# A change to a kernel

A Trainium2 kernel in raw Bass. Each change is traced through the code before it is run; then its result is given, and at the end why.

## The inputs

From the reference program:

~~~python
D_MODEL = 1024
BATCH = 1
SEQ = 256
DEPTH = 1
N_META = 16
EPS = 1e-6
N_BRANCH = 4
POOL_WINDOWS = (2, 4, 8, 16)
POOL_GROUP = 64
POOL_W = POOL_GROUP * 4
MLA_HEADS = 8
QK_NOPE = 64
QK_ROPE = 32
V_DIM = 64
Q_RANK = 256
KV_RANK = 128
ROPE_THETA = 10000.0
MLA_W = MLA_HEADS * V_DIM
Q_BLOCK = 128
CONF_W = 256
CONF_K = 31
SC_W = 256
SC_K = 3
IN_SPLITS = (POOL_W, POOL_W,
             Q_RANK, KV_RANK, QK_ROPE, MLA_W,
             2 * CONF_W, CONF_W,
             3 * SC_W, SC_W,
             N_BRANCH * D_MODEL)
IN_W = sum(IN_SPLITS)
DEPTH_2 = 2
N_MIXERS = 4
HEAD_DIM = 128
CHUNK = 64
GLA_HEADS = 4
GLA_DK = D_MODEL // 2 // GLA_HEADS
GLA_DV = D_MODEL // GLA_HEADS
GLA_GATE_RANK = 16
GLA_GATE_NORMALIZER = 16.0
GLA_COLS = (GLA_HEADS * GLA_DK, GLA_HEADS * GLA_DK, GLA_HEADS * GLA_DV, GLA_HEADS * GLA_DV, GLA_GATE_RANK)
MOBA_HEADS = D_MODEL // HEAD_DIM
MOBA_BLOCK = 256
MOBA_TOPK = 3
MOBA_QCHUNK = 16
MOBA_COLS = (D_MODEL, D_MODEL, D_MODEL)
def setup_inputs(seed=0):
    out = dict(first_inputs(seed))
    for name, value in second_inputs(seed + 1).items():
        if name != "x":
            out[name + "_2"] = value
    return out
def setup_inputs(seed=0):
    import zlib
    import numpy as np
    out = dict(_drawn_inputs(seed))
    spreads = {}
    factors = {'gate_bias': 8.0,
     'q_norm_g': 8.0,
     'kv_norm_g': 7.212,
     'conf_dw_b': 4.417,
     'conf_ln_g': 9.215,
     'conf_ln_b': 20.518,
     'gla_b_gk_2': 8.0,
     'gla_norm_g_2': 26.012,
     'pool_scale': 6.572}
    for name, (base, spread) in spreads.items():
        noise = np.random.default_rng([zlib.crc32(name.encode()), seed]).standard_normal(out[name].shape)
        drawn = base * np.exp(spread * noise) if base else spread * noise
        out[name] = __import__('jax').numpy.asarray(drawn.astype(out[name].dtype))
    for name, factor in factors.items():
        out[name] = (out[name] * factor).astype(out[name].dtype)
    return out
~~~

## The kernel

This version passes the check below. Parts that the changes do not touch are left out, as marked.

~~~python
from contextlib import ExitStack
import numpy as np
import concourse.bass as bass
import concourse.mybir as mybir
F32 = mybir.dt.float32
F32R = mybir.dt.float32r
I32 = mybir.dt.int32
ALU = mybir.AluOpType
ACT = mybir.ActivationFunctionType
AX = mybir.AxisListType
P = 128
ROWS, META, DM = 256, 16, 1024
KEYS = ROWS + META
TILES, KC = ROWS // P, DM // P
# ... lines 15 to 21 left out
CONF_K, SC_K = 31, 3
GLA_H, DK, DV, CH = 4, 128, 256, 64
# ... lines 24 to 79 left out
TURNED = [(0, 0, 4), (0, 4, 4), (1, 0, 2), (1, 2, 2), (1, 4, 4)]
# ... lines 81 to 87 left out
S0, S1 = META + P, META + ROWS
# ... lines 89 to 94 left out
def constants():
# ... lines 96 to 102 left out
    m0 = np.where(k[:, :S0] <= q + META, 0, NEG)
    m1 = np.where(k <= q + META + P, 0, NEG)
# ... lines 105 to 122 left out
class Slot:
    def __init__(self, at, index):
        self.at, self.index = at, index
    def ring(self):
        return self.at % RING
def slots(first, count):
    for j in range(count):
# ... lines 130 to 136 stand in the diff
        def place(name, cols, dt=F32):
            cols = [cols] if isinstance(cols, int) else list(cols)
            t = nc.alloc_sbuf_tensor_at(name, [P] + cols, dt, offset=cursor[0])
            cursor[0] += (int(np.prod(cols)) * 4 + 63) // 64 * 64
            return t
        ring_at = cursor[0]
        staged = place("staged", [RING, SLOT])
        cursor[0] = ring_at
        w_lo = place("w_lo", [RING, SLOT], F32R)
        w_hi = place("w_hi", [RING, SLOT], F32R)
        const = place("const", CONST_N)
        vec_rows = place("vec_rows", P)
# ... lines 149 to 160 stand in the diff
        norm_end = cursor[0]
        cursor[0] = norm_at
        pool_a = place("pool_a", [2, KEYS])
        pool_b = place("pool_b", [2, KEYS])
        pooled = place("pooled", [2, ROWS])
# ... lines 166 to 173 stand in the diff
        stats = place("stats", [2, 4, 6])
        half_pi = place("half_pi", 1)
        neg_max = place("neg_max", [2, 2])
# ... lines 177 to 188 left out
        cursor[0] = conv_at
        u_mla = place("u_mla", [4, ROWS])
        assert cursor[0] == conv_end
        glu = place("glu", [2, KEYS])
        gates_at = cursor[0]
        gates = place("gates", [KC, ROWS])
        gates_end = cursor[0]
        cursor[0] = gates_at
# ... lines 197 to 199 left out
        assert cursor[0] <= gates_end
        cursor[0] = gates_end
# ... lines 202 to 211 left out
        cursor[0] = early
        m = place("m", [KC, ROWS])
# ... lines 214 to 218 left out
        cursor[0] = pool_at
# ... lines 220 to 223 left out
        cursor[0] = max(cursor[0], early_end)
# ... lines 225 to 228 left out
        cursor[0] = sc_at
        u_mla_hi = place("u_mla_hi", [4, ROWS], F32R)
        assert cursor[0] == sc_end
# ... lines 232 to 241 left out
        cursor[0] = mid
        scores = place("scores", [2, S0 + S1])
        probs = place("probs", [2, S0 + S1])
        probsT = place("probsT", [2, 3 * P])
        metaT = place("metaT", [2, ROWS])
        cursor[0] = max(cursor[0], mid_end)
        end1 = cursor[0]
        mixed_at = region + 192
        cursor[0] = mixed_at
        m_hi = place("m_hi", [KC, ROWS], F32R)
        m_lo = place("m_lo", [KC, ROWS], F32R)
        assert cursor[0] <= end_qk
        cursor[0] = mixed_at
        gq = place("gq", [GLA_H, ROWS])
        gk = place("gk", [GLA_H, ROWS])
        la = place("la", [GLA_H, ROWS])
        la_e = place("la_e", [GLA_H, ROWS])
        gla_dead = cursor[0]
        gk_low = place("gk_low", ROWS)
        e_cum = place("e_cum", [GLA_H, ROWS])
        state_at = cursor[0]
        reset = place("reset", [GLA_H, ROWS])
        e_inv = place("e_inv", [GLA_H, ROWS])
        e_end = place("e_end", [GLA_H, ROWS])
        state_end = cursor[0]
        cursor[0] = state_at
        state = place("state", [GLA_H, NCH - 1, DV])
        assert cursor[0] == state_end
        qd = place("qd", [GLA_H, ROWS])
        ki = place("ki", [GLA_H, ROWS])
        ke = place("ke", [GLA_H, ROWS])
        ke_rows = place("ke_rows", [GLA_H * TILES, P])
# ... lines 274 to 279 stand in the diff
        o_lo = place("o_lo", [KC, ROWS], F32R)
        assert cursor[0] <= gla_dead
        cursor[0] = mixed_at
        h_hi = place("h_hi", [FCH, ROWS], F32R)
# ... lines 284 to 290 left out
        cursor[0] = mixed_at
        mo_hi = place("mo_hi", [KC, ROWS], F32R)
        mo_lo = place("mo_lo", [KC, ROWS], F32R)
# ... lines 294 to 303 left out
        assert max(end1, end2, ffn_end, end4) <= nc.sbuf_usable_end, (end1, end2, ffn_end, end4, nc.sbuf_usable_end)
        scratch = y[:].rearrange("p t c -> p (t c)")
        flat_gates = gates[:].rearrange("p c r -> p (c r)")
        m_rows, meta_h = flat_gates[0:META, 0:DM], flat_gates[0:META, DM:2 * DM]
# ... lines 308 to 312 left out
        acc = ctx.enter_context(nc.psum_tensor("acc", [P, 2, 2, 512], F32))
        misc = ctx.enter_context(nc.psum_tensor("misc", [P, 4, 512], F32))
        def sem(name):
            return ctx.enter_context(nc.semaphore(name))
        landed = [sem("landed%d" % i) for i in range(RING)]
        rounded, split, weights_used = sem("rounded"), sem("split"), sem("weights_used")
        evacuated = [sem("evacuated%d" % i) for i in range(2)]
        bank_full = [sem("bank_full%d" % i) for i in range(4)]
        bank_read = [sem("bank_read%d" % i) for i in range(4)]
        dve_chain, act_chain, pool_chain = sem("dve_chain"), sem("act_chain"), sem("pool_chain")
# ... lines 323 to 329 stand in the diff
            "mq_roped", "norm_loaded", "normed0", "normed1", "o_gated", "o_rounded", "o_ssq", "pool_loaded",
            "pool_rounded", "pool_split", "pooled_ready", "pos_loaded", "probs_ready", "q_roped", "q_spread",
            "qd_ready", "rstd0", "sc_ready", "sc_rounded", "sc_split", "sc_u", "ssq0",
            "state_ready", "stored", "swapped_k0", "swapped_k1", "swapped_k2", "swapped_k3", "swapped_q0", "swapped_q1",
# ... lines 334 to 345 left out
        def bank(name):
            return misc[:, BANK[name] % 4, :]
# ... lines 348 to 355 left out
        def slot_done(eng, stage, index):
            eng.wait_ge(weights_used, FIRST[stage] + index + 1)
        block = ctx.enter_context(nc.Block())
        @block.sync
        def _(sp):
            def slot_free(sl):
                if sl.at >= RING:
                    sp.wait_ge(weights_used, sl.at + 1 - RING)
            def load(sl, src, cols=None):
# ... lines 365 to 370 left out
                sp.dma_start(dst, src).then_inc(landed[sl.ring()], 16)
# ... lines 372 to 381 left out
            sp.dma_start(x[:, 0, :], d["x"][0, 0:P, :]).then_inc(s["x_loaded"], 16)
            sp.dma_start(m_rows, d["meta_tokens"]).then_inc(s["meta_loaded"], 16)
            sp.dma_start(x[:, 1, :], d["x"][0, P:ROWS, :]).then_inc(s["x1_loaded"], 16)
            sp.dma_start(const[:, 0:2 * P], d["constants"][:, 0:2 * P]).then_inc(s["const_loaded"], 16)
            def vec_row(name, n, loaded):
# ... lines 387 to 389 left out
                sp.dma_start(vec_rows[VEC[name]:VEC[name] + n, :], flat).then_inc(loaded, 16)
            vec_row("pre_norm_g", KC, s["g_loaded"])
            w_in = d["w_in"][0]
            def z_slots(lo, hi):
                for sl in slots(lo, hi - lo):
                    load(sl, k_half(w_in, sl.at % 2, Z_BLOCKS[sl.at // 2][1]))
# ... lines 396 to 399 left out
            sp.dma_start(const[:, 2 * P:], d["constants"][:, 2 * P:]).then_inc(s["tables_loaded"], 16)
            ukv = d["w_ukv"][0].rearrange("p (h e) -> p h e", h=HEADS)
            for i in range(2):
                sp.dma_start(w_ukv[:, i * HEADS * NOPE:(i + 1) * HEADS * NOPE].rearrange("p (h e) -> p h e", h=HEADS),
                             ukv[:, :, i * NOPE:(i + 1) * NOPE]).then_inc(s["mla_loaded"], 16)
            sp.dma_start(pos_i, d["positions_2"][0].partition_broadcast(32)).then_inc(s["pos_loaded"], 16)
            z_slots(4, 8)
            sp.wait_ge(s["cleared"], 3)
            for g in range(4):
                r = slice(g % 2 * 64, g % 2 * 64 + 64)
                sp.dma_start(w_pool[r, g // 2, r], d["pool_w"][0, g]).then_inc(s["pool_loaded"], 16)
            z_slots(8, 10)
            for c in range(2):
                uq = d["w_uq"][0][c * P:c * P + P, :].rearrange("p (h e) -> p h e", h=HEADS)
                for i, (c0, e0, e1) in enumerate(((0, NOPE, QK), (HEADS * ROPE, 0, NOPE))):
                    sp.dma_start(w_uq[:, c, c0:c0 + HEADS * (e1 - e0)].rearrange("p (h e) -> p h e", h=HEADS),
# ... lines 416 to 423 stand in the diff
            sp.wait_ge(weights_used, 23)
            sp.dma_start(gain[:], d["post_norm_g"][0].partition_broadcast(P)).then_inc(s["gain_loaded"], 16)
            for before, b in (("sc", "pool"), ("pool", "conf"), ("conf", "mla")):
# ... lines 427 to 429 left out
                    gates_half(b, h)
            for sl in slots(FIRST["y_mla"], 4):
                load(sl, k_half(d["w_out_mla"][0], 0, sl.index * 256))
# ... lines 433 to 438 stand in the diff
            by_columns("gla_k", gla, 512)
            by_rows("gla_v1", gla, 1536)
            by_rows("gla_g", gla, 2048)
# ... lines 442 to 462 left out
            sp.wait_ge(s["x_ready0"], 10)
            sp.dma_start(out[0, 0:P, :], x[:, 0, :]).then_inc(s["stored"], 16)
            for hf in range(2):
                sp.wait_ge(s["x_ready1"], 9 + hf)
                cols = slice(hf * 512, hf * 512 + 512)
                rows = P if hf == 0 else P // 2
                sp.dma_start(out[0, P:P + rows, cols], x[0:rows, 1, cols]).then_inc(s["stored"], 16)
            sp.wait_ge(s["stored"], 64)
        @block.tensor
        def _(pe):
# ... lines 473 to 476 left out
            def ready(sl):
                pe.wait_ge(split, sl.at + 1)
# ... lines 479 to 482 left out
            def t_slot(sl, p, half, mv_hi, mv_lo, kcs=4, last=True, halves=2, first=True):
# ... lines 484 to 486 left out
                lo = w_lo[:, sl.ring(), :].rearrange("p (c n) -> p c n", c=4)
                for b in range(halves):
                    for c in range(kcs):
                        cols = slice(b * P, b * P + P)
                        mm = exact(acc[:, p, b, 0:n], hi[:, c, cols], lo[:, c, cols],
# ... lines 492 to 501 left out
            def wide_slot(sl, p, half):
                ready(sl)
                hi = w_hi[:, sl.ring(), :].rearrange("p (c n) -> p c n", c=4)
                lo = w_lo[:, sl.ring(), :].rearrange("p (c n) -> p c n", c=4)
                for b in range(2):
                    for c in range(4):
                        k = half * 4 + c
                        cols = slice(b * P, b * P + P)
                        def with_both():
# ... lines 511 to 517 stand in the diff
                        else:
                            with_high()
                            mm = with_both()
                mm.then_inc(weights_used, 1)
# ... lines 522 to 527 left out
            def first_slots(turn):
                for half in range(2):
# ... lines 530 to 532 left out
                    lo = w_lo[:, ring, :].rearrange("p (c n) -> p c n", c=4)
                    def chunk(st, mv, c):
                        k = half * 4 + c
                        for b in range(2):
                            mm = pe.matmul(acc[:, pair("z0"), b, 0:KEYS], st[:, c, b * P:b * P + P], mv[:, k, :],
                                           start=k == 0 and st is hi and mv is x_hi, stop=k == KC - 1 and mv is x_lo)
                        return mm
                    for c in range(4):
                        pe.wait_ge(rounded, half + 1)
                        pe.wait_ge(s["x0_rounded"], half * 4 + c + 1)
                        chunk(hi, x_hi, c)
# ... lines 544 to 546 left out
                    for c in range(4):
                        chunk(lo, x_hi, c)
                    if half == 0:
                        turn(7)
                    for c in range(4):
                        await_read(pe, "x0_%d" % (half * 4 + c))
                        mm = chunk(hi, x_lo, c)
# ... lines 554 to 589 left out
            def n_slots(stage, names, st_hi, st_lo, lo=0, hi=None):
                for i in range(lo, COUNT[stage] if hi is None else hi):
# ... lines 592 to 596 left out
                    for c in range(2):
                        cols = slice(c * 512, c * 512 + 512)
                        for t in range(TILES):
                            rows = slice(t * P, t * P + P)
                            k = q * 2 + c
                            mm = exact(acc[:, pair(name), t, :], st_hi[:, k, rows], st_lo[:, k, rows],
                                         w_hi[:, sl.ring(), cols], w_lo[:, sl.ring(), cols],
                                         start=k == 0, stop=k == KC - 1)
                    mm.then_inc(weights_used, 1)
            def n_product(stage, tag, st_hi, st_lo, chunks_ready):
                names = [stage + "0", stage + "1"]
                def quarter(i, t):
# ... lines 609 to 613 left out
                    for c in range(2):
                        cols = slice(c * 512, c * 512 + 512)
                        k = q * 2 + c
                        mm = exact(acc[:, pair(name), t, :], st_hi[:, k, rows], st_lo[:, k, rows],
                                   w_hi[:, sl.ring(), cols], w_lo[:, sl.ring(), cols], start=k == 0, stop=k == KC - 1)
# ... lines 619 to 634 left out
            def open_bank(name):
                u = BANK[name]
                if u >= 4:
                    pe.wait_ge(bank_read[u % 4], u // 4)
                return misc[:, u % 4, :]
# ... lines 640 to 644 left out
            def turn_rows(tag, u):
                t, lo, n = TURNED[u]
                b = open_bank("%s_%d" % (tag, u))
                pe.wait_ge(s["x_ready%d" % t], 2 * (int(tag[1]) - 1) + lo // 4 + 1)
# ... lines 649 to 660 stand in the diff
            keep_awake(open_bank("x0_0"), 3)
            pe.wait_ge(s["rstd0"], 1)
            keep_awake(open_bank("x0_0"), 1)
            def turn_x0(c):
                if c % 4 == 0:
                    pe.wait_ge(s["normed%d" % (c // 4)], 3)
                b = open_bank("x0_%d" % c)
                cols = slice(c * P, c * P + P)
                pe.transpose(b[:, 0:META], meta_h[:, cols], ident[0:META, 0:META])
                for t in range(TILES):
                    tr = pe.transpose(b[:, META + t * P:META + t * P + P], y[:, t, cols], ident)
# ... lines 672 to 674 left out
            def z(lo, hi, meta=True):
                t_stage(lo, hi - lo, lo // 2, x_hi if meta else xm_hi, x_lo if meta else xm_lo)
            first_slots(turn_x0)
            pe.wait_ge(s["vec_loaded"], 16 * (len(VEC_ROWS) - 1))
            filled(pe.transpose(open_bank("vec")[:, 0:VEC_N], vec_rows[0:VEC_N, :], ident[0:VEC_N, 0:VEC_N]), "vec")
# ... lines 680 to 682 left out
            filled(pe.matmul(open_bank("ssq_kv")[:, 0:KEYS], ones, sq_kv[:], start=True, stop=True), "ssq_kv")
            await_out(pe, "z1")
            b = open_bank("ssq_cq")
# ... lines 686 to 692 left out
            for j in range(3):
                b = open_bank("uq%d" % j)
# ... lines 695 to 699 left out
            for j in range(HEADS // 2):
                filled(pe.matmul(open_bank("kn%d" % j)[:, 0:KEYS], w_ukv[:, 2 * j * NOPE:2 * j * NOPE + P], kv_z[:], start=True, stop=True),
# ... lines 702 to 722 left out
            def y_slot(b, i, u_hi, u_lo):
# ... lines 724 to 726 left out
                lo = w_lo[:, sl.ring(), :].rearrange("p (c n) -> p c n", c=2)
# ... lines 728 to 774 left out
            def mla_heads(j):
# ... lines 776 to 780 left out
                for part in range(3):
                    for i in (2 * j, 2 * j + 1):
# ... lines 783 to 788 left out
                        else:
                            mm = pe.matmul(dst[:, P:ROWS], vt[:, 2, cols], probsT[:, i % 2, ROWS:ROWS + P], start=False, stop=True)
                mm.then_inc(s["heads_done"], 1)
# ... lines 792 to 807 left out
            def y_mla(i, first, last):
# ... lines 809 to 813 left out
                lo = w_lo[:, sl.ring(), :].rearrange("p (c n) -> p c n", c=4)
                for c in range(first, last):
                    if i == 0:
                        pe.wait_ge(s["u_mla_split"], c + 1)
                    for b in range(2):
                        cols = slice(b * P, b * P + P)
                        mm = exact(acc[:, pair("y_mla%d" % i), b, 0:ROWS], hi[:, c, cols], lo[:, c, cols],
# ... lines 821 to 829 left out
            y_mla(2, 0, 4)
            y_mla(3, 0, 4)
            n_product("w_o", "x1", m_hi, m_lo, lambda q: pe.wait_ge(s["m_split"], q + 1))
            n_first("gla_v0", "gla_v0", "x1")
# ... lines 834 to 839 stand in the diff
                for i in range(2):
                    c = 2 * j + i
                    mm = pe.matmul(b[:, i * ROWS:(i + 1) * ROWS], w_gk[96:P, c * DK:(c + 1) * DK], gk_low[96:P, :],
                                   start=True, stop=True)
                filled(mm, "la%d" % j)
            t_stage(FIRST["gla_k"], 4, OUT["gla_k0"], xt_hi, xt_lo)
            n_slots("gla_v1", ["gla_v1"], xt_hi, xt_lo)
            pe.wait_ge(s["qd_ready"], 1)
            pe.wait_ge(s["ki_ready"], 1)
            for j in range(2):
                b = open_bank("sg%d" % j)
# ... lines 851 to 858 left out
            for j in range(2):
                b = open_bank("ke%d" % j)
# ... lines 861 to 864 left out
            n_slots("gla_g", ["gla_g0", "gla_g1"], xt_hi, xt_lo, 0, 2)
# ... lines 866 to 869 left out
            def updates(heads):
                for hd in heads:
                    even, odd = open_bank("upd%da" % hd), open_bank("upd%db" % hd)
                    for n in range(NCH - 1):
                        b = (even, odd)[n % 2]
                        part = slice(n % 2 * CH, n % 2 * CH + CH)
                        mm = pe.matmul(b[:, n // 2 * DV:n // 2 * DV + DV], ke_rows[part, hd * TILES + n // 2, :],
                                       gv[part, n // 2, hd * DV:(hd + 1) * DV], start=True, stop=True)
# ... lines 878 to 881 left out
            n_slots("gla_g", ["gla_g0", "gla_g1"], xt_hi, xt_lo, 2, 3)
            updates((2, 3))
            n_slots("gla_g", ["gla_g0", "gla_g1"], xt_hi, xt_lo, 3, 4)
            pe.wait_ge(s["intra_ready"], 2)
# ... lines 886 to 923 left out
            def swiglu(layer):
# ... lines 925 to 951 left out
                def down_ready(k):
                    if k % 2 == 0:
                        pe.wait_ge(s["h_split"], layer * FCH // 2 + k // 2 + 1)
# ... lines 955 to 1039 left out
        def _(act):
# ... lines 1041 to 1046 left out
            def round_slots(upto):
                for at in range(begun[0], min(upto, TOTAL)):
                    k = at % RING
                    act.wait_ge(landed[k], (at // RING + 1) * 16)
# ... lines 1051 to 1053 left out
                    nc.scalar.copy(hi, raw).then_inc(rounded, 1)
# ... lines 1055 to 1064 left out
            act.wait_ge(s["cleared"], 1)
            nc.scalar.activation(y[:, 0, :], x[:, 0, :], ACT.Square, accum_out=ssq[:, 0:1])
            act.wait_ge(s["meta_loaded"], 16)
            nc.scalar.activation(meta_h, m_rows, ACT.Square, accum_out=ssq[0:META, 1:2]).then_inc(s["ssq0"], 1)
# ... lines 1069 to 1073 left out
            await_read(act, "vec_g")
# ... lines 1075 to 1081 left out
            for sl in slots(0, COUNT["z"]):
# ... lines 1083 to 1097 left out
                elif what in ("sc_c", "sc_x"):
                    lo = META - SC_K + 1
# ... lines 1100 to 1108 left out
                if what == "sc_gate":
                    act.wait_ge(s["trig_args"], 1)
                    act.wait_ge(s["cleared"], 4)
# ... lines 1112 to 1115 left out
                    nc.scalar.copy(q_rope, bank("uq0")).then_inc(read_sem("uq0"), 1)
# ... lines 1117 to 1122 left out
                    for j in range(HEADS // 2):
                        await_full(act, "kn%d" % j)
                        nc.scalar.copy(kT[0:NOPE, 2 * j, :], bank("kn%d" % j)[0:NOPE, 0:KEYS])
                        nc.scalar.copy(kT[0:NOPE, 2 * j + 1, :], bank("kn%d" % j)[NOPE:P, 0:KEYS]).then_inc(read_sem("kn%d" % j), 1)
                    act.wait_ge(s["cleared"], 5)
                    for i, n in enumerate((META, P, P)):
                        await_full(act, "vt%d" % i)
                        nc.scalar.copy(vt[0:n, i, :], bank("vt%d" % i)[0:n, :]).then_inc(read_sem("vt%d" % i), 1)
                if sl.at == 23:
                    act.wait_ge(s["sc_u"], 1)
                    nc.scalar.copy(u_sc_hi[:], sc_acc[:]).then_inc(s["sc_rounded"], 1)
                if sl.at == 25:
                    await_read(act, "pool")
                    nc.scalar.copy(u_pool_hi[:], pool_gate[:]).then_inc(s["pool_rounded"], 1)
# ... lines 1137 to 1153 left out
            for before, b in (("sc", "pool"), ("pool", "conf")):
                for h in range(2):
                    lead(Slot(FIRST["y_%s%d" % (before, h)], 0))
                    stage = "gate_%s%d" % (b, h)
                    for sl in slots(FIRST[stage], 4):
# ... lines 1159 to 1170 left out
                        if stage == "gate_conf1" and sl.index == 1:
                            act.wait_ge(s["conf_u"], 1)
                            nc.scalar.copy(u_conf_hi[:], conv[:]).then_inc(s["conf_rounded"], 1)
            def mla_probsT(i):
                await_full(act, "pt%d" % i)
                nc.scalar.copy(probsT[:, i % 2, :], bank("pt%d" % i)[:, 0:3 * P]).then_inc(read_sem("pt%d" % i), 1)
                await_full(act, "pm%d" % i)
                nc.scalar.copy(metaT[0:META, i % 2, :], bank("pm%d" % i)[0:META, 0:ROWS]).then_inc(read_sem("pm%d" % i), 1)
            def mla_u_hi(i):
                await_out(act, "heads%d" % i)
                nc.scalar.copy(u_mla_hi[:, i, :], u_mla[:, i, :]).then_inc(s["u_mla_rounded"], 1)
            act.wait_ge(s["meta_cleared"], 1)
            for n in range(HEADS + 2):
                g = n - 1 - n // 5
                lead(Slot(FIRST["y_conf0"] + n, n))
                if n % 5 and g % 2 == 1:
# ... lines 1187 to 1189 left out
                    nc.scalar.activation(gates[:, 2 * b, :], acc[:, pair(name), 0, 0:ROWS], ACT.Identity,
                                         bias=gate_bias("mla", 2 * b))
                    copy_out(gates[:, 2 * b + 1, :], acc[:, pair(name), 1, 0:ROWS], name, ACT.Identity,
# ... lines 1193 to 1211 left out
            for i in range(4):
# ... lines 1213 to 1216 left out
                nc.scalar.copy(halves(m_hi, i), halves(m, i)).then_inc(s["m_rounded"], 1)
            junk = m[:].rearrange("p c r -> p (c r)")
            def squares(t, hf):
                k = 2 * t + hf
                return nc.scalar.activation(junk[:, k * 512:(k + 1) * 512], acc[:, pair("w_o%d" % hf), t, :], ACT.Square,
                                            accum_out=ssq[:, k:k + 1])
            for sl in slots(FIRST["w_o"], 8):
                if sl.index < 6:
                    lead(sl)
            for hf in range(2):
                act.wait_ge(s["tail_part"], PARTS["w_o"] + hf + 1)
                act.wait_ge(s["m_split"], 4)
                squares(0, hf).then_inc(s["wo_ssq"], 1)
            slot_done(act, "w_o", 3)
            squares(1, 0).then_inc(s["wo_ssq"], 1)
            def round_rows(tag, u):
# ... lines 1233 to 1239 stand in the diff
            def after_tail(stage, tag):
                last = FIRST[stage] + COUNT[stage] - 1
                round_rows(tag, 0)
                if stage == "w_o":
                    slot_done(act, "w_o", 7)
# ... lines 1245 to 1251 left out
            def rows_out(dst, name, stage):
                slot_done(act, stage, 3)
                copy_out(dst, acc[:, pair(name), :, :], name)
            after_tail("w_o", "x1")
# ... lines 1256 to 1261 left out
            slot_done(act, "gla_gk", 1)
            copy_out(gk_low[96:P, :], acc[96:P, pair("gla_gk"), 0, 0:ROWS], "gla_gk")
            for sl in slots(FIRST["gla_q"], 4):
                lead(sl)
                if sl.index % 2 == 1:
                    slot_done(act, "gla_q", sl.index)
                    name = "gla_q%d" % (sl.index // 2)
                    copy_out(halves(gq, sl.index // 2), out_t(name), name, scale=float(DK) ** -0.5)
            for sl in slots(FIRST["gla_k"], 4):
                lead(sl)
                if sl.index == 0:
                    for j in range(2):
                        await_full(act, "la%d" % j)
                        for i in range(2):
                            c = 2 * j + i
                            ab = nc.scalar.activation(la_e[:, c, :], bank("la%d" % j)[:, i * ROWS:(i + 1) * ROWS], ACT.Abs,
# ... lines 1278 to 1295 left out
            def round_gated(hf):
                for j in (2 * hf, 2 * hf + 1):
                    await_full(act, "ot%d" % j)
                    nc.scalar.copy(halves(o_hi, j), bank("ot%d" % j).rearrange("p (c r) -> p c r", c=2)).then_inc(s["o_rounded"], 1)
            for sl in slots(FIRST["gla_g"], 8):
                lead(sl)
                if sl.index == 0:
                    act.wait_ge(s["zeroed"], 2)
                    for j in range(2):
# ... lines 1305 to 1307 left out
                        nc.scalar.copy(intra[CH:P, 4 * j:4 * j + 4, CH:P], b[CH:P]).then_inc(read_sem("sg%d" % j), 1)
# ... lines 1309 to 1324 left out
                if sl.index % 4 == 3:
# ... lines 1326 to 1329 left out
                    else:
                        nc.scalar.activation(gg[:, :, 512:768], acc[:, pair("gla_g1"), :, 0:256], ACT.Silu).then_inc(s["gg1_ready"], 1)
# ... lines 1332 to 1336 left out
            def swiglu(layer):
                tag = "gu%d" % layer
                for sl in slots(FIRST[tag], COUNT[tag]):
# ... lines 1340 to 1350 left out
                    if sl.index >= 8 and sl.index % 4 == 1:
                        b = sl.index // 4
                        gate = "gate%d_%d" % (layer, b)
                        if b < LAST_H:
                            await_out(act, gate)
                            nc.scalar.activation(h_gate[:], gate_sum[:], ACT.Silu).then_inc(s["h_gated"], 1)
# ... lines 1357 to 1359 left out
                    if sl.index in (5, 7) or sl.index >= 8 and sl.index % 4 == 3:
                        if b < LAST_H:
                            act.wait_ge(s["hidden_ready"], layer * (FCH // 2 - 1) + b + 1)
                        else:
                            await_out(act, "up%d_%d" % (layer, b))
                        nc.scalar.copy(halves(h_hi, b), hidden[:]).then_inc(s["h_rounded"], 1)
# ... lines 1366 to 1375 left out
            def moba_probsT(i):
                await_full(act, "mt%d" % i)
                nc.scalar.copy(mprobsT[:, i, :], bank("mt%d" % i)[:, 0:P + ROWS]).then_inc(read_sem("mt%d" % i), 1)
# ... lines 1379 to 1419 left out
        def _(dve):
# ... lines 1421 to 1428 left out
            def split_slots(upto):
                for at in range(begun[0], min(upto, TOTAL)):
                    k = at % RING
                    dve.wait_ge(rounded, at + 1)
                    lo, raw, hi = w_lo[:, k, :], staged[:, k, :], w_hi[:, k, :].bitcast(F32)
                    if FIRST["gla_gk"] <= at < FIRST["gla_q"]:
                        lo, raw, hi = gk_columns(lo), gk_columns(raw), gk_columns(hi)
                    nc.vector.tensor_tensor(lo, raw, hi, ALU.subtract).then_inc(split, 1)
# ... lines 1437 to 1439 left out
            def rest(dst, src, hi):
                return nc.vector.tensor_tensor(dst, src, hi.bitcast(F32), ALU.subtract)
# ... lines 1442 to 1484 left out
            def read(ins, name):
                ins.then_inc(read_sem(name), 1)
            dve.wait_ge(s["x1_loaded"], 16)
            dve.wait_ge(s["cleared"], 1)
# ... lines 1489 to 1498 left out
            await_full(dve, "vec_g")
            read(nc.vector.tensor_copy(vec[:, 0:KC], bank("vec_g")[:, 0:KC]), "vec_g")
            await_read(dve, "vec_g")
# ... lines 1502 to 1551 left out
            def conv_taps(lo, hi):
                for j in range(lo, hi):
                    k = CONF_K - 1 - j
                    for c in range(2):
# ... lines 1556 to 1559 left out
                        else:
                            r0 = max(0, j - META)
                            dve.wait_ge(dve_chain, conv_last[c])
                            ins = nc.vector.scalar_tensor_tensor(conv[:, c, r0:], glu[:, c, META + r0 - j:KEYS - j], w,
# ... lines 1564 to 1609 left out
            for sl in slots(0, COUNT["z"]):
# ... lines 1611 to 1623 left out
                if sl.at == 11:
                    dve.wait_ge(s["glu_ready"], 1)
# ... lines 1626 to 1637 left out
                if sl.at == 24:
                    dve.wait_ge(s["sc_rounded"], 1)
                    rest(u_sc_lo[:], sc_acc[:], u_sc_hi[:]).then_inc(s["sc_split"], 1)
# ... lines 1641 to 1685 left out
            for sl in slots(FIRST["gate_sc"], 8):
                lead(sl)
                if sl.index == 0:
                    dve.wait_ge(s["pool_rounded"], 1)
                    rest(u_pool_lo[:], pool_gate[:], u_pool_hi[:]).then_inc(s["pool_split"], 1)
# ... lines 1691 to 1693 left out
            for before, b in (("sc", "pool"), ("pool", "conf")):
                for h in range(2):
# ... lines 1696 to 1700 left out
                    for sl in slots(FIRST[stage], 4):
# ... lines 1702 to 1710 left out
                        if stage == "gate_conf1" and sl.index == 2:
                            dve.wait_ge(s["conf_rounded"], 1)
                            rest(u_conf_lo[:], conv[:], u_conf_hi[:]).then_inc(s["conf_split"], 1)
# ... lines 1714 to 1727 left out
            def mla_gated(i):
                dve.wait_ge(s["heads_done"], i + 1)
                taken(nc.vector.tensor_tensor(u_mla[:, i, :], acc[:, pair("heads%d" % i), 0, 0:ROWS], mla_gate[:, i, :],
                                              ALU.mult), "heads%d" % i)
            def mla_rest(i):
                dve.wait_ge(s["u_mla_rounded"], i + 1)
                rest(u_mla_lo[:, i, :], u_mla[:, i, :], u_mla_hi[:, i, :]).then_inc(s["u_mla_split"], 1)
# ... lines 1735 to 1750 left out
            for i in range(5):
                if i < 4:
                    dve.wait_ge(s["mla_gates"], i + 1)
                    slot_done(dve, "y_mla", i)
# ... lines 1755 to 1758 left out
                if i >= 1:
                    dve.wait_ge(s["m_rounded"], i)
                    rest(halves(m_lo, i - 1), halves(m, i - 1), halves(m_hi, i - 1)).then_inc(s["m_split"], 1)
                if i < 4:
                    lead(Slot(FIRST["y_mla"] + i, i))
            def post_gain(t, hf):
                name = "w_o%d" % hf
                cols = slice(hf * 512, hf * 512 + 512)
                ins = nc.vector.tensor_tensor(y[:, t, cols], acc[:, pair(name), t, :], gain[:, cols], ALU.mult)
                if t == TILES - 1:
                    taken(ins, name)
                else:
                    count(ins)
            def rest_rows(tag, u):
# ... lines 1773 to 1780 stand in the diff
            for t in range(TILES):
                dve.wait_ge(s["wo_ssq"], 2 * t + 1)
                post_gain(t, 0)
# ... lines 1784 to 1797 left out
            def residual(t, name, hf, counted=False):
                cols = slice(hf * 512, hf * 512 + 512)
                ins = nc.vector.scalar_tensor_tensor(y[:, t, cols], x[:, t, cols], ALPHA, acc[:, pair(name), t, :], ALU.mult, ALU.add)
# ... lines 1801 to 1814 left out
            def norm_tile(k, t):
# ... lines 1816 to 1823 left out
                dve.wait_ge(s["gain_scaled"], k + 2)
# ... lines 1825 to 1910 left out
            def gate_head(hd):
                if hd == 2:
                    dve.wait_ge(s["gg1_ready"], 1)
# ... lines 1914 to 1921 left out
            def states(hd):
# ... lines 1923 to 1925 left out
                nc.vector.tensor_copy(state[:, hd, 0, :], bank(a)[:, 0:DV]).then_inc(s["state_ready"], 1)
# ... lines 1927 to 1974 left out
            def swiglu(layer):
                tag = "gu%d" % layer
                for sl in slots(FIRST[tag], COUNT[tag]):
# ... lines 1978 to 1981 left out
                    if sl.index in (5, 7) or sl.index >= 8 and sl.index % 4 == 3:
# ... lines 1983 to 1990 left out
                        elif wide:
                            dve.wait_ge(s["h_gated"], layer * (LAST_H - 2) + b - 1)
                        else:
                            await_out(dve, "gate%d_%d" % (layer, b))
                        if layer or b:
                            dve.wait_ge(s["h_split"], layer * (FCH // 2) + b)
                        if wide:
                            await_out(dve, up)
                            nc.vector.tensor_tensor(hidden[:], h_gate[:], up_sum[:], ALU.mult).then_inc(s["hidden_ready"], 1)
                        else:
                            taken(nc.vector.tensor_tensor(hidden[:], h_gate[:], out_t(up), ALU.mult), up)
                        dve.wait_ge(s["h_rounded"], layer * (FCH // 2) + b + 1)
                        rest(halves(h_lo, b), hidden[:], halves(h_hi, b)).then_inc(s["h_split"], 1)
# ... lines 2004 to 2025 left out
            def moba_rest(i):
                name = "moba_heads%d" % (i // 2)
                dve.wait_ge(s["mo_rounded"], i + 1)
                rest(halves(mo_lo, i), acc[:, pair(name), i % 2, :].rearrange("p (h r) -> p h r", h=2),
# ... lines 2030 to 2049 left out
        def _(pool):
            chained = [0]
            def link(ins):
                chained[0] += 1
# ... lines 2054 to 2060 stand in the diff
            await_out(pool, "z2")
            src, reach = pool_v, 1
            for g, dst in enumerate((pool_a, pool_b, pool_a, pool_b)):
                w = 2 * reach
                lo = w - 1
                link(nc.gpsimd.tensor_tensor(dst[:, :, lo:], src[:, :, lo:], src[:, :, lo - reach:KEYS - reach], ALU.add))
                r = slice(g % 2 * 64, g % 2 * 64 + 64)
                link(nc.gpsimd.tensor_scalar(pooled[r, g // 2, :], dst[r, g // 2, META:], 1.0 / w, None, ALU.mult))
                ins = nc.gpsimd.tensor_tensor(pooled[r, g // 2, :], pooled[r, g // 2, :], pool_v[r, g // 2, META:], ALU.subtract)
# ... lines 2070 to 2077 left out
            nc.gpsimd.tensor_tensor(glu[:], glu[:], glu_g[:], ALU.mult).then_inc(s["glu_ready"], 1)
            await_out(pool, "z5")
            await_out(pool, "z6")
            lo = META - SC_K + 1
            nc.gpsimd.tensor_tensor(sc_x[:, :, lo:], sc_c[:, :, lo:], sc_x[:, :, lo:], ALU.mult).then_inc(s["sc_ready"], 1)
# ... lines 2083 to 2102 left out
            def scale_gain(loaded, n, factor=ROOT_F):
                pool.wait_ge(loaded, n)
                nc.gpsimd.tensor_scalar(gain[:], gain[:], factor, None, ALU.mult).then_inc(s["gain_scaled"], 1)
            scale_gain(s["gain_loaded"], 16, ROOT_F * DM ** 0.5)
# ... lines 2107 to 2115 stand in the diff
                pool.wait_ge(s["x_ready1"], 2 * k + 2)
                pool.dma_start(gain[:], d["ln_g_2"][k // 2, k % 2].partition_broadcast(P)).then_inc(s["norm_loaded"], 16)
                pool.dma_start(shift[:], d["ln_b_2"][k // 2, k % 2].partition_broadcast(P)).then_inc(s["norm_loaded"], 16)
# ... lines 2119 to 2126 left out
            for c in range(2):
                if c == 1:
                    pool.wait_ge(s["intra_ready"], 1)
                blk = intra[c * CH:c * CH + CH, :, c * CH:c * CH + CH]
                nc.gpsimd.affine_select(out=blk, in_=blk, pattern=[[0, GLA_H * TILES], [1, CH]], compare_op=ALU.is_ge, fill=0.0,
                                        base=0, channel_multiplier=-1).then_inc(s["intra_ready"], 1)
            pool.wait_ge(s["gk_loaded"], 32)
            pool.wait_ge(s["intra_ready"], 2)
            await_out(pool, "gla_g0")
            for t in range(TILES):
                g = gg[:, t, 0:512].rearrange("p (h e) -> p h e", h=2)
                last = nc.gpsimd.tensor_tensor(g, g, head_gain[:].unsqueeze(1).to_broadcast([P, 2, DV]), ALU.mult)
# ... lines 2139 to 2154 left out
_NAMES = ["x", "meta_tokens", "pre_norm_g", "w_in", "gate_bias", "pool_w", "pool_scale", "w_out_pool", "q_norm_g", "w_uq",
          "kv_norm_g", "w_ukv", "w_out_mla", "conf_dw_w", "conf_dw_b", "conf_ln_g", "conf_ln_b", "w_out_conf", "sc_dw_w",
          "w_out_sc", "w_o", "post_norm_g", "positions_2", "gla_w_in_2", "gla_w_gk_2", "gla_b_gk_2", "gla_norm_g_2",
# ... lines 2158 to 2170 left out
~~~

## The check

Each version is built for the chip and then run in the instruction-level simulator with its race detector on. The run must end, and the outputs must be finite and agree with the reference within bounds. A version can fail by a data race, a semaphore race, a deadlock, NaN or inf, wrong values, a read of memory that it has not written, or a refusal by the build. The simulator fills memory that was never written with NaN and refuses most reads of bytes that still belong to an earlier tile.

## Change 1, to the kernel above

~~~diff
--- before.py
+++ after.py
@@ -130,7 +130,7 @@
         yield Slot(first + j, j)
 def lead_of(at):
     return min(LEAD, 3 + at // 2)
-PLANE_PAD = 16
+PITCH = 320
 def hybrid_stack(nc, d, out):
     with ExitStack() as ctx:
         cursor = [(nc.sbuf_base + 63) // 64 * 64]
@@ -149,12 +149,15 @@
         vec = place("vec", P)
         x = place("x", [TILES, DM])
         y = place("y", [TILES, DM])
-        planes = place("x_parts", 2 * KC * KEYS + PLANE_PAD, F32R)
-        x_hi = planes[:, 0:KC * KEYS].rearrange("p (k r) -> p k r", k=KC)
-        x_lo = planes[:, KC * KEYS + PLANE_PAD:].rearrange("p (k r) -> p k r", k=KC)
+        cursor[0] = (cursor[0] + 255) // 256 * 256
+        assert ring_at % 256 == 128
+        planes = place("x_parts", 2 * KC * PITCH, F32R)
+        def plane(at, n):
+            return bass.AP(planes, at, [[2 * KC * PITCH, P], [PITCH, KC], [1, n]])
+        x_hi, x_lo = plane(0, KEYS), plane(KC * PITCH, KEYS)
+        xt_hi, xt_lo = plane(META, ROWS), plane(KC * PITCH + META, ROWS)
         def x_pair(k):
-            high = x_hi[:, k, 0:ROWS]
-            return bass.AP(high.tensor, high.offset, [high.ap[0], [KC * KEYS + PLANE_PAD, 2], high.ap[-1]])
+            return bass.AP(planes, k * PITCH + META, [[2 * KC * PITCH, P], [KC * PITCH, 2], [1, ROWS]])
         norm_at = cursor[0]
         gain = place("gain", DM)
         shift = place("shift", DM)
@@ -166,8 +169,6 @@
         assert cursor[0] <= norm_end
         cursor[0] = norm_end
         trig = place("trig", [2, ROWS])
-        w_gk = place("w_gk", GLA_H * DK)
-        head_gain = place("head_gain", DV)
         ssq = place("ssq", 8)
         rs = place("rs", [3, 8])
         mu_var = place("mu_var", [2, 2])
@@ -274,6 +275,8 @@
         gv = place("gv", [TILES, GLA_H * DV])
         gg = place("gg", [TILES, GLA_H * DV])
         intra = place("intra", [GLA_H * TILES, P])
+        w_gk = place("w_gk", GLA_H * DK)
+        head_gain = place("head_gain", DV)
         end2 = cursor[0]
         cursor[0] = mixed_at
         o_hi = place("o_hi", [KC, ROWS], F32R)
@@ -323,7 +326,7 @@
         s = {n: sem(n) for n in (
             "cleared", "conf_rounded", "conf_sig", "conf_split", "conf_squared", "conf_u", "conf_zn", "const_loaded",
             "conv_done", "cum_ready", "e_ready", "end_ready", "exp_done", "gain_loaded", "gain_scaled", "gg0_ready",
-            "gg1_ready", "gk_loaded", "glu_ready", "h_gated", "h_rounded", "hidden_ready", "h_split", "heads_done", "intra_ready",
+            "gg1_ready", "gk_cleared", "gk_loaded", "glu_ready", "h_gated", "h_rounded", "hidden_ready", "h_split", "heads_done", "intra_ready",
             "k_spread", "ke_ready", "ki_ready", "kr_roped", "kv_normed", "la_abs", "la_log", "m_added", "m_exp",
             "m_heads_done", "m_max", "m_probs", "m_ready", "m_rounded", "m_split", "g_loaded", "max_ready", "meta_cleared",
             "meta_loaded", "mk_roped", "mla_gates", "mla_loaded", "mo_rounded", "mo_split",
@@ -416,8 +419,6 @@
                                  uq[:, :, e0:e1]).then_inc(s["mla_loaded"], 16)
                     z_slots(10 + 2 * (2 * c + i), 12 + 2 * (2 * c + i))
             z_slots(18, COUNT["z"])
-            sp.dma_start(w_gk[P - 16:P, :], d["gla_w_gk_2"][0]).then_inc(s["gk_loaded"], 16)
-            sp.dma_start(head_gain[:], d["gla_norm_g_2"][0].partition_broadcast(P)).then_inc(s["gk_loaded"], 16)
             def gates_half(b, h):
                 by_columns("gate_%s%d" % (b, h), w_in, GATE_COL0 + BRANCH[b] * DM + h * 512)
             by_columns("gate_sc", w_in, GATE_COL0 + BRANCH["sc"] * DM)
@@ -433,6 +434,9 @@
             by_rows("w_o", d["w_o"][0])
             gla = d["gla_w_in_2"][0]
             by_rows("gla_v0", gla, 1024)
+            slot_done(sp, "w_o", 0)
+            sp.dma_start(w_gk[P - 16:P, :], d["gla_w_gk_2"][0]).then_inc(s["gk_loaded"], 16)
+            sp.dma_start(head_gain[:], d["gla_norm_g_2"][0].partition_broadcast(P)).then_inc(s["gk_loaded"], 16)
             for sl in slots(FIRST["gla_gk"], 2):
                 load(sl, k_half(gla, sl.index, 3088 - P, P), cols=P)
             by_columns("gla_q", gla, 0)
@@ -511,7 +515,7 @@
                             return pe.matmul(acc[:, p, b, :].rearrange("p (s n) -> p s n", s=2), hi[:, c, cols],
                                              x_pair(k), start=k == 0, stop=k == KC - 1)
                         def with_high():
-                            return pe.matmul(acc[:, p, b, 0:ROWS], lo[:, c, cols], x_hi[:, k, 0:ROWS], start=False, stop=False)
+                            return pe.matmul(acc[:, p, b, 0:ROWS], lo[:, c, cols], xt_hi[:, k, :], start=False, stop=False)
                         if k == 0:
                             with_both()
                             mm = with_high()
@@ -649,12 +653,11 @@
                 for c in range(n):
                     tr = pe.transpose(b[:, c * P:c * P + P], x[:, t, (lo + c) * P:(lo + c) * P + P], ident)
                 filled(tr, "%s_%d" % (tag, u))
-            xt_hi, xt_lo = x_hi[:, :, 0:ROWS], x_lo[:, :, 0:ROWS]
             xm_hi, xm_lo = x_hi[:, :, META:KEYS], x_lo[:, :, META:KEYS]
             xs_hi, xs_lo = x_hi[:, :, META - SC_K + 1:KEYS], x_lo[:, :, META - SC_K + 1:KEYS]
             pe.wait_ge(s["cleared"], 2)
             for _ in range(10):
-                pe.matmul(open_bank("vec_g")[:, 0:2 * P], w_gk[:, 0:P], w_gk[:, 0:2 * P], start=True, stop=True)
+                pe.matmul(open_bank("vec_g")[:, 0:2 * P], probsT[:, 0, 0:P], probsT[:, 0, 0:2 * P], start=True, stop=True)
             pe.wait_ge(s["const_loaded"], 16)
             pe.wait_ge(s["g_loaded"], 16)
             filled(pe.transpose(open_bank("vec_g")[:, 0:KC], vec_rows[0:KC, :], ident[0:KC, 0:KC]), "vec_g")
@@ -834,6 +837,7 @@
             t_stage(FIRST["gla_gk"], 2, OUT["gla_gk"], xt_hi, xt_lo, halves=1)
             t_stage(FIRST["gla_q"], 4, OUT["gla_q0"], xt_hi, xt_lo)
             pe.wait_ge(s["gk_loaded"], 32)
+            pe.wait_ge(s["gk_cleared"], 1)
             await_out(pe, "gla_gk")
             for j in range(2):
                 b = open_bank("la%d" % j)
@@ -1233,7 +1237,7 @@
                 t, lo, n = TURNED[u]
                 name = "%s_%d" % (tag, u)
                 await_full(act, name)
-                nc.scalar.copy(x_hi[:, lo:lo + n, t * P:t * P + P], bank(name)[:, 0:n * P]
+                nc.scalar.copy(xt_hi[:, lo:lo + n, t * P:t * P + P], bank(name)[:, 0:n * P]
                                .rearrange("p (c r) -> p c r", c=n)).then_inc(s["x_rounded"], 1)
                 if t == 0:
                     nc.scalar.copy(y[:, 0, lo * P:(lo + n) * P], bank(name)).then_inc(read_sem(name), 1)
@@ -1773,8 +1777,8 @@
                 t, lo, n = TURNED[u]
                 name = "%s_%d" % (tag, u)
                 dve.wait_ge(s["x_rounded"], 5 * (int(tag[1]) - 1) + u + 1)
-                read(rest(x_lo[:, lo:lo + n, t * P:t * P + P], bank(name)[:, 0:n * P].rearrange("p (c r) -> p c r", c=n),
-                          x_hi[:, lo:lo + n, t * P:t * P + P]), name)
+                read(rest(xt_lo[:, lo:lo + n, t * P:t * P + P], bank(name)[:, 0:n * P].rearrange("p (c r) -> p c r", c=n),
+                          xt_hi[:, lo:lo + n, t * P:t * P + P]), name)
             dve.wait_ge(s["gain_scaled"], 1)
             for sl in slots(FIRST["w_o"], 6):
                 lead(sl)
@@ -2054,7 +2058,7 @@
                 ins.then_inc(pool_chain, 1)
                 pool.wait_ge(pool_chain, chained[0])
             nc.gpsimd.memset(ssq[:], 0.0).then_inc(s["cleared"], 1)
-            nc.gpsimd.memset(w_gk[:], 0.0).then_inc(s["cleared"], 1)
+            nc.gpsimd.memset(probsT[:, 0, 0:2 * P], 0.0).then_inc(s["cleared"], 1)
             nc.gpsimd.memset(w_pool[:], 0.0).then_inc(s["cleared"], 1)
             nc.gpsimd.memset(half_pi[:], float(np.pi / 2)).then_inc(s["cleared"], 1)
             nc.gpsimd.memset(vt[:, 0, :], 0.0).then_inc(s["cleared"], 1)
@@ -2107,9 +2111,13 @@
             def rest_tile0(tag):
                 for j in range(2):
                     await_read(pool, "%s_%d" % (tag, j))
-                    nc.gpsimd.tensor_tensor(x_lo[:, 4 * j:4 * j + 4, 0:P], y[:, 0, j * 512:j * 512 + 512]
-                                            .rearrange("p (c r) -> p c r", c=4), x_hi[:, 4 * j:4 * j + 4, 0:P].bitcast(F32),
+                    nc.gpsimd.tensor_tensor(xt_lo[:, 4 * j:4 * j + 4, 0:P], y[:, 0, j * 512:j * 512 + 512]
+                                            .rearrange("p (c r) -> p c r", c=4), xt_hi[:, 4 * j:4 * j + 4, 0:P].bitcast(F32),
                                             ALU.subtract).then_inc(s["x_rest"], 1)
+            slot_done(pool, "w_o", 0)
+            pool.wait_ge(s["gain_scaled"], 1)
+            nc.gpsimd.memset(w_gk[96:P - 16, :], 0.0).then_inc(s["gk_cleared"], 1)
+            pool.wait_ge(s["gk_cleared"], 1)
             rest_tile0("x1")
             def load_norm(k):
                 pool.wait_ge(s["x_ready0"], 2 * k + 2)
~~~

### Trace

1. The diff, in order.
- `PITCH = 320` replaces `PLANE_PAD`. `planes` becomes 2*8*320 words, aligned to 256 bytes, with `assert ring_at % 256 == 128`. `x_hi`, `x_lo`, `xt_hi` and `xt_lo` become hand-built APs, and `x_pair`, already one, gets a new offset and steps.
- `w_gk` and `head_gain` move from the lasting area to just behind `intra`.
- Semaphore `gk_cleared` is added.
- On SP, the two `gk_loaded` DMAs move behind the `gla_v0` loads and `slot_done(sp, "w_o", 0)`.
- On PE, `with_high` reads `xt_hi`, the local `xt` definition goes, the warm-up matmuls read `probsT`, and the `la` matmuls also wait for `gk_cleared`.
- On ACT, DVE and Pool, `round_rows`, `rest_rows` and `rest_tile0` write `xt_*`.
- On Pool, the second memset targets `probsT[:, 0, 0:2 * P]`, and a late memset of `w_gk[96:P - 16, :]` is added.

2. Plane bounds. A partition's row is 5120 words. `plane(0, KEYS)` reaches 7*320+272 = 2512, below 2560, so hi does not run into lo. `plane(KC * PITCH + META, ROWS)` reaches 2560+16+2240+256 = 5072. Rows are 320 apart with 272 used. Dim 0 steps exactly one row, 5120, which is the Trainium skill's SBUF rule that partitions come from dim 0 alone. Every later step stays inside that row.

3. `x_pair(k)`: offset k*320+16, then step 2560 with count 2, then 256 elements. At k=0 it covers 16..271 and 2576..2831. At k=7 it covers 2256..2511 and 4816..5071. These are the bytes of `xt_hi[:, k, :]` and `xt_lo[:, k, :]`. The moving operand is 512 wide, one PSUM bank, as before.

4. Do writers and readers of the second half agree on the shift by META? ACT writes `xt_hi[:, lo:lo+n, t*P:t*P+P]`, which is columns 16..143 for t=0 and 144..271 for t=1. DVE `rest_rows` and Pool `rest_tile0` use the same indices. `t_stage`, `n_slots` and `with_high` read `xt_*`, and `x_pair` covers the same columns. Every printed use of the old `0:ROWS` form is replaced. The first phase still uses 0..271 through `x_hi`, and `xm`/`xs` slice it as before. Left-out lines that name these planes cannot be checked.

5. Name scope: `xt_hi` is now made in `hybrid_stack`, so the ACT, DVE and Pool closures see it. The old local binding on PE is removed, so nothing shadows it. `bass.AP(planes, ...)` takes the handle that `high.tensor` supplied before, with its F32R dtype.

6. Warm-up reads. Pool issues memset `ssq` (+1), then memset `probsT` (+1). PE does `wait_ge(s["cleared"], 2)` and reads 128 and 256 columns of `probsT[:, 0, :]`, exactly the 256 cleared columns on all partitions. `probsT` is F32, as `w_gk` was. The `cleared` totals are unchanged: SP still waits for 3, and ACT for 1, 4 and 5. The output bank `vec_g` is overwritten by a transpose afterwards.

7. Does another early buffer own the `probsT` bytes? `probsT` lies at mid + 3328 + 3328 and takes 3072 bytes. `cursor[0] = max(cursor[0], mid_end)` shows that this area is shared. What stands at `mid` is left out. A producer there that runs from z products onward is ordered behind the warm-up by PE order, whereas an early DMA without such a wait would not be. The printed lines name no such buffer, so this remains a risk rather than a finding.

8. The late load of `w_gk`. `slot_done(sp, "w_o", 0)` is `weights_used >= FIRST["w_o"] + 1`. PE reaches that only after all `y_mla` slots, and `heads` and `probsT` uses come before it too. The `w_o` product also waits for `m_split`, which follows `m_rounded` on ACT, so the mixer's DVE and ACT work on `m` is behind it too.

9. Where does `w_gk` lie? From `mixed_at`: gq, gk, la, la_e 16384; gk_low 1024; e_cum 4096; reset, e_inv, e_end 12288; qd, ki, ke 12288; ke_rows 4096; gv and gg 16384; intra 4096. The sum is 70656, then 2048 and 1024 bytes. Could ACT's `junk = m[:]`, written by `squares` after slot 0, overlap? `m` is at `early`, whose distance from `mixed_at` is left out, and so are the contents under `w_gk`. No printed line puts them together.

10. Space: `planes` goes from 4368*4 = 17472 to 20480 bytes, +3008. The removed pair frees 3072, and alignment adds at most 192. `end1` therefore grows by at most 128, and `end2` by at most 3200. The full totals cannot be formed because placements are left out. `ring_at % 256 == 128` depends on `nc.sbuf_base`, which is not printed either.

11. Zero rows. The `la` matmuls read `w_gk[96:P]`. Pool clears 96..111 and the DMA fills 112..127, so all 32 rows are written. The partitions are disjoint, so the DMA and the memset need no order between them. PE waits for `gk_loaded` 32, which is two DMAs of 16 and thus full completion of both, and for `gk_cleared` 1. `gk_low[96:P]` is copied whole from PSUM by ACT, and PE awaits it with `await_out(pe, "gla_gk")`. Rows 0..111 of the old zero fill are not otherwise read in the printed lines.

12. `head_gain`: Pool still waits for `gk_loaded` 32 before its multiply on `gg`. The new memset on Pool reads nothing, and its neighbour wait on `gk_cleared` is its own completed increment. No other printed wait counts `gk_cleared`, so it has one setter and one value.

13. Deadlock: SP stops before the `gla_gk` loads until `w_o` slot 0 is used. That slot needs `w_o` data, issued earlier, and `m_split`. Even if PE makes a pass over all eight `w_o` slots before releasing slot 0, they and the `gla_v0` slots were issued before SP's wait. ACT rounds slots in order, so a stall at a `gla_gk` slot falls after the `w_o` slots are rounded. A look-ahead reaching `gla_gk` from `y_mla` slot 3 would need to span 13 slots, and the load at `w_o`+12 with a ring of 12 or fewer already waited for this count. RING is not printed, but no cycle appears.

14. Pool's `slot_done(pool, "w_o", 0)` comes after `scale_gain`, so DVE's `gain_scaled` wait is served. `rest_tile0("x1")` needs banks filled after `w_o` slot 0 anyway, so the delay closes no cycle.

15. Weighing: no certain fault is found. The riskiest new access is the SP write of `w_gk` into shared space, covered by `slot_done(sp, "w_o", 0)`. Next is the early `probsT` memset, whose neighbours are unseen. The forecast is a pass; a data race through an unseen overlay is the leading alternative.

Verdict before the run: it passes the check (chance of passing: 75 in 100).

### Result

The version passed the check. It also gave the right result on a Trainium2 chip.

## Why change 1 passed

A near version failed with a data race:

~~~text
RaceCondition: Serialization hazard (Pool instruction with Q7 core 6 writing SBUF partitions 96-111 then Pool instruction with Q7 core 0 writing SBUF partitions 96-111): the earlier instruction is Pool instruction #39 and engine Pool is only synchronized with Pool instructions through #38 when the current instruction issues; two Q7 cores both reading, or both writing, the same 16 SBUF partitions at the same time can corrupt data and hang the Pool engine (seen on trn2 hardware). Make the Pool engine wait for the earlier instruction's completion before it issues the current one.
Earlier instruction:
[cut]
~~~

From that version to this one:

~~~diff
--- before.py
+++ after.py
@@ -2116,5 +2116,7 @@
                                             ALU.subtract).then_inc(s["x_rest"], 1)
             slot_done(pool, "w_o", 0)
+            pool.wait_ge(s["gain_scaled"], 1)
             nc.gpsimd.memset(w_gk[96:P - 16, :], 0.0).then_inc(s["gk_cleared"], 1)
+            pool.wait_ge(s["gk_cleared"], 1)
             rest_tile0("x1")
             def load_norm(k):
~~~

The place most easily broken is `nc.gpsimd.memset(w_gk[96:P - 16, :], 0.0)`. In a Pool compute instruction the Q7 cores are counted from the operand's start partition, so this 16-partition memset runs on core 0 over partitions 96-111. Full-height Pool instructions reach those partitions with core 6. The Trainium skill's GPSIMD page says consecutive Pool instructions are not a barrier between cores; the message adds the deciding rule: two cores both writing, or both reading, the same 16 partitions at once can corrupt data and hang the engine, whatever the bytes.

The near version lacked both new waits, and its message names core 6 writing, then core 0 writing, partitions 96-111. The earlier instruction #39 is likely the `scale_gain` multiply over `gain[:]`, which writes all 128 partitions and increments `gain_scaled`. `pool.wait_ge(s["gain_scaled"], 1)` makes Pool wait for its completion.

The reverse pair is the memset followed by the full-height `rest_tile0("x1")`, whose core 6 writes 96-111 of `xt_lo`. `pool.wait_ge(s["gk_cleared"], 1)` orders it. A version with only the first wait was not run. This version passed the check and the chip run.

The trace in hindsight. The forecast was right, but no step decided the real risk. Step 12 came nearest, noting the memset's "own completed increment", without asking which Q7 cores serve partitions 96-111; step 14 treated `gain_scaled` as serving DVE alone. Step 12's "No other printed wait counts `gk_cleared`" is wrong as written: PE also waits for it, with `pe.wait_ge(s["gk_cleared"], 1)` before the `la` matmuls, as step 11 says.

Step 8 overreaches with "DVE and ACT work on `m` is behind it too": the printed wait is `m_split` at `q + 1`, hence 1 of 4 for q=0, and the order of quarters is left out.

Steps 7, 9, 10 and 13 rested on left-out lines: what else lies under `mid`, `m` and `w_gk`, the base and the ring length. The pass settles, for the simulator, the overlay, space, assert and deadlock doubts; the chip result was also right.

To carry over. When a change adds a Pool instruction starting at a partition other than 0, work out which Q7 core serves each 16 partitions for it and for its Pool neighbours on both sides, and look for a completion wait wherever different cores meet.
